# A change to a kernel

A Trainium2 kernel in raw Bass. Each change is traced through the code before it is run; then its result is given, and at the end why.

## The inputs

From the reference program:

~~~python
D_MODEL = 1024
BATCH = 1
SEQ = 256
DEPTH = 2
MLA_HEADS = 8
MLA_Q_LORA = 256
MLA_KV_LORA = 128
MLA_NOPE = 64
MLA_ROPE = 32
MLA_V = 64
MLA_WIDTH = MLA_HEADS * MLA_V
DIFF_HEADS = 4
DIFF_HEAD_DIM = 64
DIFF_WIDTH = DIFF_HEADS * 2 * DIFF_HEAD_DIM
DIFF_ROT = DIFF_HEAD_DIM // 4
ROPE_THETA = 500000.0
Q_BLOCK = 128
DEEPNORM_ALPHA = (2 * DEPTH) ** 0.25
DEEPNORM_BETA = (8 * DEPTH) ** -0.25
LN_EPS = 1e-5
RMS_EPS = 1e-6
IN_SPLITS = (MLA_Q_LORA, MLA_KV_LORA, MLA_ROPE, MLA_WIDTH,
             DIFF_WIDTH, DIFF_WIDTH, DIFF_WIDTH, DIFF_WIDTH, 2 * D_MODEL)
IN_COLS = sum(IN_SPLITS)
GRID_W = 64
CTX_LEN = 256
N_MIXERS = 2
N_HEADS = 16
N_KV_HEADS = 4
HEAD_DIM = 64
GROUP = N_HEADS // N_KV_HEADS
Q_WIDTH = N_HEADS * HEAD_DIM
KV_WIDTH = N_KV_HEADS * HEAD_DIM
WINDOW = 128
BLOCK = 128
SPAN = BLOCK + 2 * WINDOW
ROPE_BASE = 10000.0
AXIS_DIM = HEAD_DIM // 2
FOURIER_GROUPS = 4
FOURIER_GROUP_CH = D_MODEL // FOURIER_GROUPS
D_FF = 2816
N_MOD = 9
NEG_INF = -1e30
def setup_inputs(seed=0):
    out = dict(first_inputs(seed))
    for name, value in second_inputs(seed + 1).items():
        if name != "x":
            out[name + "_2"] = value
    return out
def setup_inputs(seed=0):
    import zlib
    import numpy as np
    out = dict(_drawn_inputs(seed))
    spreads = {}
    factors = {'g_q': 8.0,
     'w_q_up': 3.138,
     'g_kv': 8.0,
     'w_kv_up': 2.707,
     'diff_lambda': 3.002,
     'g_diff': 8.0,
     'w_branch_a': 2.687,
     'b_merge': 8.0,
     'mod_b_2': 4.091,
     'attn_bqkv_2': 8.0,
     'attn_sink_2': 8.0}
    for name, (base, spread) in spreads.items():
        noise = np.random.default_rng([zlib.crc32(name.encode()), seed]).standard_normal(out[name].shape)
        drawn = base * np.exp(spread * noise) if base else spread * noise
        out[name] = __import__('jax').numpy.asarray(drawn.astype(out[name].dtype))
    for name, factor in factors.items():
        out[name] = (out[name] * factor).astype(out[name].dtype)
    return out
~~~

## The kernel

This version passes the check below. Parts that the changes do not touch are left out, as marked.

~~~python
import math
from contextlib import ExitStack, contextmanager
import numpy as np
import concourse.bass as bass
from concourse import mybir
F32 = mybir.dt.float32
F32R = mybir.dt.float32r
ACT = mybir.ActivationFunctionType
ALU = mybir.AluOpType
AX = mybir.AxisListType
P = 128
TOK = 256
NT = TOK // P
D = 1024
KD = D // P
LAYERS = 2
# ... lines 17 to 22 left out
WIDE = 4608
GATE_A, Q_D, K_D, V_D, GATE_B, GATES = 0, 512, 1024, 1536, 2048, 2560
# ... lines 25 to 34 left out
FF = 2816
FC = 256
N_FC = FF // FC
KF = FF // P
N_MOD = 9
MOD_COLS = N_MOD * KD
MOD_CHUNKS = N_MOD * D // 512
CTX_CHUNKS = 5 * D // 512 // LAYERS
FGROUPS, FCH = 4, 256
FHALF = FCH // 2 + 1
RAW_SLOTS = 5
PIECE = 1024
LOAD = 2 * PIECE
RAW_PIECES = 2 * RAW_SLOTS
SPLIT_SLOTS = 6
EARLY = 2
# ... lines 51 to 56 stand in the diff
KEPT_EARLY = 2
SUM_COLS = 48
ROOM = 23600
ACC = ["acc0", "acc1", "acc2", "acc3"]
TURN = ["turn0", "turn1"]
SCORE = ["score0", "score1"]
# ... lines 63 to 69 left out
C_LAT, C_CTX, G_Q, G_KV, G_DIFF, N_SMALL = 0, KD, 2 * KD, 2 * KD + 4, 2 * KD + 6, 2 * KD + 8
class Counts:
    def __init__(self):
        self.value, self.steps = {}, {}
    def next(self, name, n=1):
        self.value[name] = self.value.get(name, 0) + n
        self.steps[name] = self.steps.get(name, 0) + n
        return self.value[name]
# ... lines 78 to 80 left out
    def loop(self, eng, times, per):
        before, steps = dict(self.value), dict(self.steps)
        with eng.Fori(0, times) as turn:
            for name, n in per.items():
                self.value[name] = before.get(name, 0) + turn * n
            yield turn
# ... lines 87 to 90 left out
            self.steps[name] = steps.get(name, 0) + times * n
def piece_part(r, i):
    at = i % LAYER_PIECES if i < LAYERS * LAYER_PIECES else 4
# ... lines 94 to 99 stand in the diff
        def sb(name, shape, dt=F32):
            return scope[0].enter_context(nc.sbuf_tensor(name, shape, dt))
        def sem(name):
            return ctx.enter_context(nc.semaphore(name))
        gate_vectors = nc.dram_tensor("gate_vectors", (N_GATES, D), F32).ap()
# ... lines 105 to 107 left out
        raw = sb("raw", [P, RAW_SLOTS, LOAD])
# ... lines 109 to 119 left out
        wide = sb("wide", [P, NT, WIDE])
# ... lines 121 to 124 left out
        lam_sum = sb("lam_sum", [P, LAYERS * 2])
# ... lines 126 to 188 left out
        ln_rows = sb("ln_rows", [P, 2, D])
        cols = sb("cols", [P, N_SMALL])
        modb = sb("modb", [P, LAYERS, MOD_COLS])
        mod_lat = sb("mod_lat", [P, LAYERS, MOD_COLS])
        mod_ctx = sb("mod_ctx", [P, MOD_COLS])
        silu_c = sb("silu_c", [P, 2 * KD])
        sink = sb("sink", [P, AH])
        neg_sink = sb("neg_sink", [P, AH])
        lam_const = sb("lam_const", [P, 2 * LAYERS])
        neg_lam = sb("neg_lam", [P, LAYERS])
# ... lines 199 to 204 left out
        inv_std = sb("inv_std", [P, NT, 2])
# ... lines 206 to 220 left out
        modb_rows = work[0:MOD_COLS, 1024:1024 + LAYERS * P].rearrange("p (l n) -> p l n", l=LAYERS)
        small_rows = work[0:N_SMALL, 1536:1536 + P]
# ... lines 223 to 227 left out
        att_out = gated[:, 0, 0:2 * TOK].rearrange("p (s q) -> p s q", s=2)
        att_scale = gated[:, 0, 2 * TOK:4 * TOK].rearrange("p (s q) -> p s q", s=2)
        att_probs = att_work[:].rearrange("p (s i t n) -> p s i t n", s=2, i=2, t=NT)
# ... lines 231 to 237 stand in the diff
        turn_hi = sem("turn_hi")
        turn_scaled = sem("turn_scaled")
        x_in = sem("x_in")
# ... lines 241 to 244 left out
        x_ready = sem("x_ready")
# ... lines 246 to 269 left out
        lam_ready = sem("lam_ready")
        lam_exp = sem("lam_exp")
        out_done = sem("out_done")
        ctx_in = sem("ctx_in")
        ctx_ready = sem("ctx_ready")
# ... lines 275 to 280 stand in the diff
        gate_in = sem("gate_in")
        k_twice_ready = sem("k_twice_ready")
        exps_ready = sem("exps_ready")
# ... lines 284 to 291 left out
        def _(sp):
            c = Counts()
            slot_at = [0]
            sp.dma_start(x[:], a["x"][0].rearrange("(t p) d -> p t d", p=P)).then_inc(x_in, 16)
            sp.dma_start(ident[:], a["ident"]).then_inc(x_in, 16)
            sp.dma_start(modb_rows, a["mod_b_2"].rearrange("l (v p) -> v l p", p=P)).then_inc(small_in, 16)
            sp.dma_start(lam_rows, a["diff_lambda"].rearrange("l a d -> (l a d)").partition_broadcast(P)).then_inc(small_in, 16)
            sp.dma_start(sink[:], a["attn_sink_2"][0].partition_broadcast(P)).then_inc(small_in, 16)
# ... lines 300 to 305 left out
            ):
                sp.dma_start(small_rows[at:at + n, :], src).then_inc(small_in, 16)
            def slot():
                n = slot_at[0]
                slot_at[0] += 1
                if n >= RAW_SLOTS:
                    sp.wait_ge(piece_done, SPLIT_SLOTS + 2 * (n - RAW_SLOTS + 1))
                return n % RAW_SLOTS
            def load(view, src):
# ... lines 315 to 322 stand in the diff
            w_in = a["w_in"].rearrange("l (k p) n -> l p k n", p=P)
            w_q = a["w_q_up"].rearrange("l (k p) (h n) -> l p k h n", p=P, h=2)
            w_kv = a["w_kv_up"].rearrange("l p (h n) -> l p h n", n=256)
# ... lines 326 to 330 left out
            for l in range(LAYERS):
# ... lines 332 to 348 left out
            w_up = a["ffn_wi_2"].rearrange("l j (k p) (h n) -> l j p k h n", p=P, h=2)
            w_down = a["ffn_wo_2"].rearrange("l j (k p) n -> l j p k n", p=P)
            w_qkv = a["attn_wqkv_2"].rearrange("l (k p) n -> l p k n", p=P)
            def ffn(l, j):
                def up(at):
                    for k in (0, 4):
# ... lines 355 to 361 stand in the diff
                for it in range(N_FC // 2):
                    for u in range(2):
                        up(bass.ds(it * (2 * FC) + FC * (u + 1), FC))
                for it in range(2):
                    for u in range(4):
                        down(bass.ds(it * 8 + 2 * u, 2))
                for k in range(16, KF, 2):
                    down(slice(k, k + 2))
# ... lines 370 to 373 left out
            ffn(0, 0)
            ffn(0, 0)
            for n in (0, 1, 2, 2):
                halves(w_qkv[0, :, :, n * 512:n * 512 + 512])
            square(a["attn_wo_2"])
            ffn(0, 1)
# ... lines 380 to 389 stand in the diff
            pool.dma_start(tables[:], a["tables"].rearrange("(t p) n -> p t n", p=P)).then_inc(consts_in, 16)
            pool.dma_start(lam_const[:], a["lam_const"]).then_inc(consts_in, 16)
            w_mod = a["mod_w_2"].rearrange("l (k p) n -> l p k n", p=P)
            def mod_load(l, at):
                for i in range(4):
                    s = i % MOD_RING
                    pool.wait_ge(mod_step, 2 * c.next("mod load"))
                    pool.dma_start(mod_raw[:, s, :, :], w_mod[l, :, 2 * i:2 * i + 2, at]).then_inc(mod_in[s], 16)
# ... lines 398 to 400 left out
            def norm_rows(gamma, beta):
                pool.dma_start(ln_rows[:, 0, :], gamma.partition_broadcast(P)).then_inc(ln_in, 16)
                pool.dma_start(ln_rows[:, 1, :], beta.partition_broadcast(P)).then_inc(ln_in, 16)
            def gate_load(mod, j, stored):
# ... lines 405 to 407 left out
                pool.dma_start(gate_vectors[n].rearrange("(p k) -> p k", k=KD), mod[:, v:v + KD]).then_inc(gate_out, 16)
# ... lines 409 to 411 left out
            with c.loop(pool, LAYERS, {"x": 2, "mod load": 24}) as l:
                pool.wait_ge(x_ready, c.next("x", 2))
                mod_load(0, bass.ds(l * (5 * 512), 512))
                for t in range(NT):
                    pool.dma_start(wide[:, t, GATES:GATES + 2 * D], a["b_merge"][l].partition_broadcast(P)).then_inc(bias_in, 16)
# ... lines 417 to 421 left out
            pool.wait_ge(x_ready, c.next("x", 2))
# ... lines 423 to 427 left out
            pool.wait_ge(x_ready, c.next("x", 2))
# ... lines 429 to 436 left out
            for u in range(AH // 2):
# ... lines 438 to 440 left out
                nc.gpsimd.tensor_tensor(xT_lo[:, u, :], att_out[:, u % 2, :], xT_hi[:, u, :].bitcast(F32), ALU.subtract).then_inc(out_split, 1)
            pool.wait_ge(x_ready, c.next("x", 2))
# ... lines 443 to 447 left out
            pool.wait_ge(x_ready, c.next("x", 2))
# ... lines 449 to 451 left out
            pool.wait_ge(x_ready, c.next("x", 2))
            norm_rows(a["ln_g_2"][1, 1], a["ln_b_2"][1, 1])
            gate_load(mod_lat[:, 1, :], 1, LAYERS + 3)
            pool.wait_ge(x_ready, c.next("x", 2))
# ... lines 456 to 458 left out
        def _(pe):
# ... lines 460 to 480 left out
            def turn(src, tile_ready=None, group_ready=None, groups=range(4), wait=(0, 0)):
                order = [(t, g) for t in range(NT) for g in groups] if tile_ready else [(t, g) for g in groups for t in range(NT)]
                banks, turn_of, after = {}, {}, []
                for t, g in order:
                    if tile_ready and g == groups[0]:
                        if wait[t]:
                            keep_busy("acc0", wait[t])
                        tile_ready()
                    if t == 0:
                        if group_ready:
                            group_ready(g)
                        b = turn_bank(g)
                        banks[g], turn_of[g] = take(b), b
                        after.append((b, c.now(b) + 1))
                    for k in range(2):
                        m = nc.tensor.transpose(banks[g][:, k * TOK + t * P:k * TOK + t * P + P], src(t, 2 * g + k), ident[:])
                    if t == NT - 1:
                        m.then_inc(full[turn_of[g]], 1)
                return after
            def x_tile():
                pe.wait_ge(x_ready, c.next("x"))
            def turn_tile(t):
                x_tile()
                after = []
# ... lines 505 to 512 left out
            def project_first(banks, kept):
                if not kept:
                    keep_busy("score0", 2)
                slots, after = [], [turn_tile(0)]
# ... lines 517 to 575 left out
            def keep_busy(b, n):
                landed(b)
                for _ in range(n):
                    nc.tensor.matmul(bank[b][:, 0:P], ident[:], ones[:], start=True, stop=True)
# ... lines 580 to 601 left out
            for l in range(LAYERS):
                m = nc.tensor.transpose(dst[:, l * MOD_COLS:(l + 1) * MOD_COLS], modb_rows[:, l, :],
                                        ident[0:MOD_COLS, 0:MOD_COLS])
            m.then_inc(full[b], 1)
            b = next_turn()
# ... lines 607 to 614 stand in the diff
                        b = next_turn()
                        dst = take(b)
                        for i, f in enumerate(tiles):
# ... lines 618 to 621 left out
                project(ACC[0:2], 4, n=LOW, after=after)
# ... lines 623 to 712 left out
                for h in range(HEADS):
                    ready = c.now(SCORE[h % 2]) + 1
# ... lines 715 to 717 left out
                    pe.wait_ge(moved[SCORE[h % 2]], ready)
# ... lines 719 to 742 left out
                after = turn(lambda t, k: wide[:, t, GATE_A + k * P:GATE_A + k * P + P], groups=range(2))
# ... lines 744 to 754 left out
                after = turn(merged, group_ready=merged_half, groups=range(2))
                after += turn(merged, lambda: pe.wait_ge(merged_ready, c.next("merged")), groups=range(2, 4))
# ... lines 757 to 760 left out
            def ffn(after, mods, then=None, kept=False, by_tile=True):
# ... lines 762 to 780 left out
                last = turn_hidden(0)
# ... lines 782 to 789 left out
                for k in range(KF - 4):
                    if k == 4 and then:
                        after = then()
# ... lines 793 to 796 left out
                pe.wait_ge(moved[last], last_at)
# ... lines 798 to 810 left out
            def turn_x(wait=(0, 0)):
                return turn(lambda t, k: x[:, t, k * P:k * P + P], x_tile, wait=wait)
# ... lines 813 to 815 left out
            def attention(after):
                for n in range(3):
                    if n == 2:
                        ctx_turned = turn(lambda t, k: ctx_x[:, t, k * P:k * P + P], lambda: pe.wait_ge(ctx_ready, c.next("ctx")))
# ... lines 820 to 885 left out
                project(ACC[0:2], 4, ready=lambda i: pe.wait_ge(out_split, 2 * i + 2))
                project_by_tile(ACC[2:4])
            def fourier():
                after = [turn_tile(0)]
# ... lines 890 to 904 left out
                after = []
# ... lines 906 to 918 left out
            after = turn_x(wait=(0, 6))
            keep_busy("acc0", 5)
            after = ffn(after, True, turn_ctx_in, by_tile=False)
            after = ffn(after, True, turn_x, by_tile=False)
            attention(after)
            ffn(None, True)
            ffn(None, True, kept=True)
            fourier()
            ffn(None, False)
        @block.scalar
        def _(act):
            c = Counts()
            split_at, turn_at = [0], [0]
            def split(n=1):
                for _ in range(n):
# ... lines 934 to 941 stand in the diff
            def filled(b):
                act.wait_ge(full[b], c.next(b))
                return bank[b]
            def products(n):
                act.wait_ge(piece_done, c.next("piece", n) + SPLIT_SLOTS)
            def step(i):
                i.then_inc(act_step, 1)
                act.wait_ge(act_step, c.next("step"))
# ... lines 950 to 954 left out
            def turn_plain(hi, groups=range(4), scale=1.0):
                for g in groups:
                    src = filled(turn_bank(g))
                    nc.scalar.activation(hi[:, 2 * g:2 * g + 2, :].rearrange("p k n -> p (k n)"), src[:],
                                         ACT.Copy, scale=scale).then_inc(turn_hi, 1)
            def turn_by_feature(g, scales, place):
                src = filled(turn_bank(g))
                for i, (scale, shift) in enumerate(scales):
                    at = slice(i * TOK, i * TOK + TOK)
                    if shift is None:
                        m = nc.scalar.activation(place[:, at], src[:, at], ACT.Copy, scale=scale)
                    else:
                        m = nc.scalar.activation(place[:, at], src[:, at], ACT.Identity, bias=shift, scale=scale)
                m.then_inc(turn_scaled, 1)
            b = next_turn()
# ... lines 970 to 979 stand in the diff
            def norm_root(x=x, ahead=LEAD, then=None):
                if ahead:
                    split(EARLY)
                for t in range(NT):
                    act.wait_ge(mean_ready, c.next("mean"))
                    step(nc.scalar.activation(squares[:, t, :], x[:, t, :], ACT.Square, bias=neg_mean[:, t:t + 1],
                                              accum_out=square_sum[:, t:t + 1]))
                    nc.scalar.activation(inv_std[:, t, 0:1], square_sum[:, t:t + 1], ACT.Sqrt, bias=eps[:], scale=1.0 / D).then_inc(std_ready, 1)
                    if t == 0 and ahead:
                        split(2)
                    if t == 0 and then:
# ... lines 991 to 999 stand in the diff
                    if function != ACT.Copy:
                        nc.scalar.preload_act_table(function)
# ... lines 1002 to 1006 left out
                chunk(ACC[2:4], lambda t: wide[:, t, GATE_A:GATE_A + 512], ACT.Silu)
# ... lines 1008 to 1016 left out
                for n in range(4):
# ... lines 1018 to 1020 left out
                    chunk(ACC[n % 2 * 2:n % 2 * 2 + 2], lambda t: wide[:, t, Q_D + 512 * n:Q_D + 512 * n + 512],
                          ACT.Silu if Q_D + 512 * n == GATE_B else ACT.Copy)
                split(3)
                products(4)
                for half in range(2):
                    for t in range(NT):
# ... lines 1027 to 1032 stand in the diff
                for half in range(2):
                    for t in range(NT):
                        nc.scalar.activation(k_a[:, t, 4 * half:4 * half + 4, 0:NOPE], kv(half, t)[:, :, 0:NOPE], ACT.Copy).then_inc(k_moved, 1)
                c.next("acc3 moved", 4)
                for u in range(12):
                    b = turn_bank(u % 4)
                    if u % 2 == 0:
                        dst, width = (qkT[0:QK, 2 * u:2 * u + 2, :], QK) if u < 8 else (qkdT[:, 2 * (u - 8):2 * (u - 8) + 2, :], P)
                        nc.scalar.activation(dst.rearrange("p h n -> p (h n)"), filled(b)[0:width, :], ACT.Copy).then_inc(moved[b], 1)
                    else:
                        c.next(b)
                for half in range(2):
                    for t in range(NT):
                        nc.scalar.activation(v_a[:, t, half * 256:half * 256 + 256].rearrange("p (h n) -> p h n", n=DV),
                                             kv(half, t)[:, :, NOPE:NOPE + DV], ACT.Copy).then_inc(moved[ACC[2 * half + t]], 1)
# ... lines 1048 to 1058 left out
                def move_probs(h):
                    b = next_turn()
                    nc.scalar.activation(probsT[:, h % 2, :, :].rearrange("p k q -> p (k q)"), filled(b)[:], ACT.Copy).then_inc(moved[b], 1)
# ... lines 1062 to 1111 left out
            def turn_tile(mod, j, t):
                act.wait_ge(moved["score1"], c.now("score1") + 1)
                for half in range(2):
                    g = 2 * t + half
                    src, place = filled(turn_bank(g)), places[(g + 2) % 4]
                    for i in range(4):
                        at, k = slice(i * P, i * P + P), 4 * half + i
# ... lines 1119 to 1121 left out
            def ffn(src, mods, then=None, end=(LEAD, None), early=0):
                def chunk(half, n=4):
                    split(n)
                    products(4)
                    for t in range(NT):
                        nc.scalar.activation(silu_g[:, half, t, :], bank[ACC[2 * half + t]][:, FC:2 * FC], ACT.Silu).then_inc(silu_done, 1)
                def turn_hidden(k):
                    src = filled(next_turn())
                    nc.scalar.activation(hT_hi[:, k, :].rearrange("p k n -> p (k n)"), src[:], ACT.Copy).then_inc(turn_hi, 1)
                chunk(0, 4 - early)
                for it in range(N_FC // 2):
                    chunk(1)
                    turn_hidden(bass.ds(it * 4, 2))
                    chunk(0)
                    turn_hidden(bass.ds(it * 4 + 2, 2))
                turn_hidden(slice(KF - 2, KF))
                nc.scalar.preload_act_table(ACT.Sqrt)
                split(5)
                if then:
                    turn_modulated(*then)
                split(KF - 5 - LEAD)
                c.next("piece", KF)
                norm_root(src, *end)
                if mods:
                    c.next("score1")
            def attention(end):
# ... lines 1148 to 1151 left out
                for u in range(8):
                    b = turn_bank(u % 4)
                    if u not in ATT_MOVES_DVE:
                        dst = qT[:, 2 * u:2 * u + 2, :] if u < 4 else kT[:, u % 2 * 2:u % 2 * 2 + 2, (u - 4) // 2 * TOK:(u - 4) // 2 * TOK + TOK]
                        nc.scalar.activation(dst, filled(b)[:].rearrange("p (h n) -> p h n", h=2), ACT.Copy).then_inc(moved[b], 1)
                    else:
                        c.next(b)
                def exps(h):
# ... lines 1160 to 1163 left out
                    nc.scalar.activation(sink_exp[:, h, :], att_neg[:, h, :], ACT.Exp, bias=sink[:, h:h + 1]).then_inc(exps_ready, 1)
                def move_probs(u, i):
                    c.next(att_turn(u, 2 * i))
                    b = att_turn(u, 2 * i + 1)
                    nc.scalar.activation(att_probsT[:, i, :, 1, :], filled(b)[:].rearrange("p (k q) -> p k q", k=4), ACT.Copy).then_inc(moved[b], 1)
                def move_scale(u):
                    b = att_turn(u, 4)
                    nc.scalar.activation(att_scale[:, u % 2, :], filled(b)[:, 0:TOK], ACT.Copy).then_inc(moved[b], 1)
# ... lines 1172 to 1188 left out
            def fourier(end):
                for g in range(4):
                    c.next(turn_bank(g))
                for t in range(NT):
                    for g in range(FGROUPS):
                        b = ACC[g]
                        if g % 2 == 0:
                            nc.scalar.activation(spectrum[:, t, g, :], filled(b)[:, 0:2 * FHALF], ACT.Copy).then_inc(moved[b], 1)
# ... lines 1197 to 1221 left out
        def _(dve):
# ... lines 1223 to 1228 left out
            nc.vector.memset(free[:, len(BANKS):len(BANKS) + 1], 0.0).then_inc(x_ready, 2)
# ... lines 1230 to 1232 left out
            def split(n=1):
                for _ in range(n):
                    i = split_at[0]
                    split_at[0] += 1
                    dve.wait_ge(hi_ready, c.next("split"))
                    nc.vector.tensor_tensor(piece_part(w_lo[:, i % RAW_PIECES, :], i),
                                            piece_part(raw[:, i // 2 % RAW_SLOTS, i % 2 * PIECE:(i % 2 + 1) * PIECE], i),
                                            piece_part(w_hi[:, i % SPLIT_SLOTS, :], i).bitcast(F32), ALU.subtract).then_inc(lo_ready, 1)
            def step(i):
                i.then_inc(dve_step, 1)
                dve.wait_ge(dve_step, c.next("step"))
            def filled(b):
                dve.wait_ge(full[b], c.next(b))
                return bank[b]
# ... lines 1247 to 1256 left out
            def turn_plain(hi, lo, groups=range(4), scale=1.0, splits=False):
                for g in groups:
# ... lines 1259 to 1262 left out
                    nc.vector.scalar_tensor_tensor(out=sl(lo), in0=bank[b][:], scalar=scale, in1=sl(hi).bitcast(F32),
                                                   op0=ALU.mult, op1=ALU.subtract).then_inc(moved[b], 1)
                    if splits:
                        split_after(g)
            def turn_scaled_group(g, hi, lo, place):
# ... lines 1268 to 1272 left out
                nc.vector.tensor_tensor(lo, src, hi.bitcast(F32), ALU.subtract).then_inc(moved[b], 1)
            def rotate(src, heads, cos, sin, half):
# ... lines 1275 to 1277 left out
                nc.vector.tensor_tensor(r0, src, cos.unsqueeze(1).to_broadcast([P, heads, w]), ALU.mult)
                for i in range(2):
                    m = nc.vector.tensor_tensor(r1[:, :, i * half:i * half + half], src[:, :, (1 - i) * half:(1 - i) * half + half],
                                                sin[:, i * half:i * half + half].unsqueeze(1).to_broadcast([P, heads, half]), ALU.mult)
                step(m)
                return nc.vector.tensor_tensor(src, r0, r1, ALU.add)
            dve.wait_ge(consts_in, 32)
            dve.wait_ge(small_in, 16 * 8)
            pairs = lam_rows.rearrange("p (a b d) -> p a b d", b=2, d=DD)
# ... lines 1287 to 1296 stand in the diff
                dve.wait_ge(moved[b], 2)
            for j in range(3):
# ... lines 1299 to 1305 stand in the diff
                    nc.vector.scalar_tensor_tensor(out=neg_mean[:, t:t + 1], in0=x_sum[:, t, 0:1], scalar=x_sum[:, t, 1:2],
                                                   in1=mean_factor[:], op0=ALU.add, op1=ALU.mult).then_inc(mean_ready, 1)
                    if t == NT - 1 and before_end:
                        before_end()
                    dve.wait_ge(mean_ready, c.next("mean"))
                    nc.vector.scalar_tensor_tensor(out=scratch(t), in0=x[:, t, :], scalar=neg_mean[:, t:t + 1], in1=ln_rows[:, 0, :],
                                                   op0=ALU.add, op1=ALU.mult)
                    if t == NT - 1 and at_root:
# ... lines 1314 to 1321 stand in the diff
                s = k // 2 % MOD_RING
                if k % 2 == 0:
                    dve.wait_ge(mod_in[s], 16 * c.next(f"mod_in{s}"))
                w = mod_raw[:, s, k % 2, :]
                for run, end, done, name, at, free_at in ((acc_ctx[:, 0, :], acc_ctx[:, 1, :], ctx_step, "mod_ctx", C_CTX, 1),
# ... lines 1327 to 1329 left out
                    by = silu_c[:, at + k:at + k + 1]
# ... lines 1331 to 1344 left out
            def mod_store(l, at, ctx_too):
                src = filled("score1")
                if ctx_too:
                    nc.vector.tensor_tensor(mod_ctx[:, at], src[:, 4:8], modb[:, l, at], ALU.add)
                nc.vector.tensor_tensor(mod_lat[:, l, at], src[:, 0:4], modb[:, l, at], ALU.add).then_inc(moved["score1"], 1)
            def mods_stored():
                nc.vector.memset(free[:, 0:1], 0.0).then_inc(mods_ready, 1)
            def kept_store(l, j):
# ... lines 1353 to 1361 stand in the diff
                split_and_mod(8, range(8), True)
                dve.wait_ge(low_sq_ready, c.next("low_sq"))
                nc.vector.tensor_scalar(low_inv[:, 0:2], low_sq[:, 0:2], 1.0 / Q_LORA, RMS_EPS, ALU.mult, ALU.add)
                nc.vector.tensor_scalar(low_inv[:, 2:4], low_sq[:, 2:4], 1.0 / KV_LORA, RMS_EPS, ALU.mult, ALU.add).then_inc(low_var, 1)
                for t in range(NT):
                    m = rotate(low[:, t, LOW - ROPE:LOW].unsqueeze(1), 1, mla_cos[:, t, :], mla_sin[:, t, :], ROPE // 2)
                    step(m)
                dve.wait_ge(low_std, c.next("low_std"))
                step(nc.vector.reciprocal(low_inv[:], low_inv[:]))
# ... lines 1371 to 1375 left out
                ctx_chunk = lambda n: (0, bass.ds(l * (4 * CTX_CHUNKS) + 4 * n, 4), True)
# ... lines 1377 to 1407 left out
                for u in range(12):
                    b = turn_bank(u % 4)
                    if u % 2:
                        dst, width = (qkT[0:QK, 2 * u:2 * u + 2, :], QK) if u < 8 else (qkdT[:, 2 * (u - 8):2 * (u - 8) + 2, :], P)
                        nc.vector.tensor_copy(dst.rearrange("p h n -> p (h n)"), filled(b)[0:width, :]).then_inc(moved[b], 1)
# ... lines 1413 to 1416 left out
                def maxima(h, banks, scale):
# ... lines 1418 to 1423 left out
                    nc.vector.tensor_scalar(neg_max[:, h, 0:n], row_max[:, h, 0:n], -scale, None, ALU.mult).then_inc(max_ready, 1)
                def gate_values(h):
                    src = filled(ACC[h % 2])
                    for t in range(NT):
                        gate = wide[:, t, GATE_A + h * DV:GATE_A + h * DV + DV]
                        m = nc.vector.scalar_tensor_tensor(out=gate, in0=src[:, t * DV:t * DV + DV], scalar=row_inv[:, h, t:t + 1],
                                                           in1=gate, op0=ALU.mult, op1=ALU.mult)
                    m.then_inc(moved[ACC[h % 2]], 1)
                gate_at = [0]
                def move_gates(n):
                    gate_at[0] += n
                    at = gate_at[0] // 4 - 1
                    if at == (gate_at[0] - n) // 4 - 1:
                        return
                    products(4)
                    for t in range(NT):
# ... lines 1440 to 1445 stand in the diff
                    if h + 1 < HEADS:
                        maxima(h + 1, [SCORE[(h + 1) % 2]], MLA_SCALE)
                    split(HEAD_PIECES[h])
                    move_gates(HEAD_PIECES[h])
                    mod_feature((h + 3) % KD, True)
# ... lines 1451 to 1453 left out
                    step(nc.vector.reciprocal(row_inv[:, h, 0:NT], row_sum[:, h, 0:NT]))
# ... lines 1455 to 1487 left out
                nc.vector.tensor_scalar(diff_inv[:], diff_sq[:], 1.0 / (2 * DD), DIFF_EPS, ALU.mult, ALU.add).then_inc(diff_var, 1)
# ... lines 1489 to 1501 left out
                def gate_branch(branch, n, t):
                    b = ACC[2 * n + t]
                    of = wide[:, t, GATES + branch * D + n * 512:GATES + branch * D + n * 512 + 512]
                    nc.vector.scalar_tensor_tensor(out=of, in0=of, scalar=1.0, in1=bank[b][:],
                                                   op0=ALU.add, op1=ALU.mult).then_inc(moved[b], 1)
# ... lines 1507 to 1536 left out
                def add(t, n):
# ... lines 1538 to 1541 left out
                def update(t):
# ... lines 1543 to 1546 left out
                    add(t, 1)
                    b = ACC[2 + t]
                    dve.wait_ge(moved[b], c.next(b + " moved") + 1)
                products(4)
                for t in range(NT):
                    add(t, 0)
# ... lines 1553 to 1559 stand in the diff
                    sl = lambda r: r[:, 2 * g:2 * g + 2, :].rearrange("p k n -> p (k n)")
                    turn_scaled_group(g, sl(hi), sl(lo), places[g])
                    if splits:
                        split_after(g)
            def turn_tile(t, halves=range(2)):
                for half in halves:
                    sl = lambda r: r[:, 4 * half:4 * half + 4, t * P:t * P + P]
                    turn_scaled_group(2 * t + half, sl(xT_hi), sl(xT_lo), places[(2 * t + half + 2) % 4])
            def modulate_tile(t):
                lat = mod_lat[:, 1, :]
# ... lines 1570 to 1583 left out
            def post_norm(x, ready, factor, last_pieces, rows=32, first_half=None, last=False, **splits):
                dve.wait_ge(gate_in, 16 * c.next("gate"))
                def gate(t, n):
                    at, b = slice(n * 512, n * 512 + 512), ACC[2 * n + t]
                    by_chunk = lambda r: r.rearrange("q (k p) -> q k p", p=P)
                    row = gate_row[:].rearrange("q (p k) -> q k p", k=KD)[:, 4 * n:4 * n + 4, :]
                    nc.vector.scalar_tensor_tensor(out=by_chunk(gated[:, t, at]), in0=by_chunk(bank[b][:]), scalar=factor, in1=row,
                                                   op0=ALU.mult, op1=ALU.mult).then_inc(moved[b], 1)
                def add(t, n):
                    at, b = slice(n * 512, n * 512 + 512), ACC[2 * n + t]
# ... lines 1594 to 1604 left out
                def update(t):
# ... lines 1606 to 1618 left out
            def ffn(x, ready, mod, j, mods=None, rows=32, then=False, end={}, early=0):
                def chunk(half, features=(), n=4, into=None):
                    for i in range(n):
                        split()
                        if features:
                            mod_feature(features[i], False, into)
                    for t in range(NT):
                        b = ACC[2 * half + t]
                        dve.wait_ge(silu_done, c.next("silu_done"))
                        nc.vector.tensor_tensor(hidden[:, half, t, :], bank[b][:, 0:FC], silu_g[:, half, t, :], ALU.mult).then_inc(moved[b], 1)
                def turn_hidden(k):
                    b = next_turn()
                    c.next(b)
                    dve.wait_ge(turn_hi, c.next("hi"))
                    sl = lambda r: r[:, k, :].rearrange("p k n -> p (k n)")
                    nc.vector.tensor_tensor(sl(hT_lo), bank[b][:], sl(hT_hi).bitcast(F32), ALU.subtract).then_inc(moved[b], 1)
                chunk(0, n=4 - early)
                for it in range(N_FC // 2):
                    kept = mod_kept[:].rearrange("p m n -> p (m n)")[:, bass.ds(it * 512, 512)]
                    chunk(1, range(0, 4) if mods else (), into=kept)
                    turn_hidden(bass.ds(it * 4, 2))
                    chunk(0, range(4, 8) if mods else (), into=kept)
                    turn_hidden(bass.ds(it * 4 + 2, 2))
                turn_hidden(slice(KF - 2, KF))
                acc_uses(6, 5)
                split_and_mod(5, range(5) if mods else ())
                if then:
                    turn_modulated(splits=False)
                split_and_mod(3, range(5, 8) if mods else (), into=mod_kept[:, MOD_KEPT - 1, :])
                split(KF - 8 - LEAD)
                c.next("piece", 4 * N_FC)
                post_norm(x, ready, 0.5, KF, rows, **end)
                if mods:
                    kept_store(*mods)
            def attention():
# ... lines 1654 to 1669 left out
                for n in range(3):
# ... lines 1671 to 1682 left out
                    for t in range(NT):
                        b = ACC[(0 if n % 2 == 0 else 2) + t]
                        nc.vector.tensor_tensor(qkv[:, t, n * 512:n * 512 + 512], bank[b][:], qkv_bias[:, n * 512:n * 512 + 512], ALU.add).then_inc(moved[b], 1)
# ... lines 1686 to 1694 left out
                for t in range(NT):
                    b = ACC[2 + t]
                    nc.vector.tensor_tensor(ctx_kv[:, t, :], bank[b][:], qkv_bias[:, AH * AD:], ALU.add).then_inc(moved[b], 1)
# ... lines 1698 to 1702 left out
                for u in range(8):
                    b = turn_bank(u % 4)
                    if u in ATT_MOVES_DVE:
                        dst = kT[:, u % 2 * 2:u % 2 * 2 + 2, (u - 4) // 2 * TOK:(u - 4) // 2 * TOK + TOK]
                        nc.vector.tensor_copy(dst, filled(b)[:].rearrange("p (h n) -> p h n", h=2)).then_inc(moved[b], 1)
# ... lines 1708 to 1710 left out
                def maxima(h):
                    for t in range(NT):
                        b = ATT_SCORE[h % 2][t]
                        nc.vector.tensor_tensor_reduce(out=att_probs[:, h // 2 % 2, h % 2, t, :], in0=filled(b)[:], in1=band[:, t, :], scale=1.0,
                                                       scalar=-3.0e38, op0=ALU.add, op1=ALU.max, accum_out=att_max[:, h, t:t + 1]).then_inc(moved[b], 1)
# ... lines 1716 to 1719 left out
                    nc.vector.tensor_scalar(att_neg[:, h, :], att_max[:, h, :], -ATT_SCALE, neg_sink[:, h:h + 1], ALU.mult, ALU.min).then_inc(max_ready, 1)
# ... lines 1721 to 1724 left out
                def move_probs(u, i):
                    b = att_turn(u, 2 * i)
                    nc.vector.tensor_copy(att_probsT[:, i, :, 0, :], filled(b)[:].rearrange("p (k q) -> p k q", k=4)).then_inc(moved[b], 1)
# ... lines 1728 to 1730 left out
                def scale_out(u):
                    if u > 1:
                        dve.wait_ge(out_split, u - 1)
                    nc.vector.tensor_tensor(att_out[:, u % 2, :], filled(ATT_OUT)[:, 0:TOK], att_scale[:, u % 2, :], ALU.mult).then_inc(out_scaled, 1)
# ... lines 1735 to 1754 left out
            def fourier():
                for t in range(NT):
                    for g in range(FGROUPS):
# ... lines 1758 to 1760 left out
                        if g % 2:
                            nc.vector.tensor_copy(spectrum[:, t, g, :], filled(b)[:, 0:2 * FHALF]).then_inc(moved[b], 1)
# ... lines 1763 to 1769 left out
                post_norm(x, x_ready, 1.0, 4, first_half=lambda: products(4), **by_tile)
            c.next("acc0 moved", LAYERS * 14)
            turn_modulated()
            at_once = dict(between=split, before_end=lambda: split(LEAD - EARLY - 1))
            ffn(x, x_ready, mod_lat[:, 0, :], 0, mods=(0, 2), then=True, end=at_once)
            ffn(ctx_x, ctx_ready, mod_ctx, 0, mods=(1, 0), rows=0, then=True, end=at_once)
            attention()
            second_tile()
            ffn(x, x_ready, mod_lat[:, 0, :], 2, mods=(1, 1), end=by_tile)
            second_tile()
# ... lines 1780 to 1786 stand in the diff
    cos, sin = np.cos(angle), np.sin(angle)
    return np.concatenate([cos, cos], 1), np.concatenate([-sin, sin], 1)
def shape_constants():
    at = np.arange(TOK)
    parts = [*rope(ROPE // 2, at, 500000.0, ROPE // 2), *rope(DROT // 2, at, 500000.0, DROT // 2)]
    row, col = (rope(AD // 4, p, 10000.0, AD // 2) for p in (at // 64, at % 64))
    parts += [np.concatenate([row[0], col[0]], 1), np.concatenate([row[1], col[1]], 1)]
    lam = np.array([0.8 - 0.6 * math.exp(-0.3 * l) for l in range(LAYERS)])
    near = np.abs(at[:, None] - at[None, :]) <= WINDOW
    band = np.concatenate([np.where(near, 0.0, -1e30), np.zeros((TOK, TOK))], 1)
    turn = 2.0 * np.pi * (at[:, None] * at[None, :] % TOK) / TOK
    dft = np.cos(turn), np.sin(turn)
    return {
# ... lines 1800 to 1804 left out
        "lam_const": np.tile(np.concatenate([lam, 1.0 - lam])[None, :], (P, 1)).astype(np.float32),
# ... lines 1806 to 1809 left out
def kernel(**inputs):
# ... lines 1811 to 1814 left out
    rows = np.arange(D).reshape(FGROUPS, 2, P)
# ... lines 1816 to 1824 left out
~~~

## The check

Each version is built for the chip and then run in the instruction-level simulator with its race detector on. The run must end, and the outputs must be finite and agree with the reference within bounds. A version can fail by a data race, a semaphore race, a deadlock, NaN or inf, wrong values, a read of memory that it has not written, or a refusal by the build. The simulator fills memory that was never written with NaN and refuses most reads of bytes that still belong to an earlier tile.

## Change 1, to the kernel above

~~~diff
--- before.py
+++ after.py
@@ -51,6 +51,7 @@
 LEAD = SPLIT_SLOTS - 1
 LAYER_PIECES = 64
 MOD_RING = 2
+STAGE_PIECES = [4 * N_FC + KF, 4 * N_FC + KF, 24, 4 * N_FC + KF, 4 * N_FC + KF, 8, 4 * N_FC + KF]
 BRANCH_FEATURES = [(3, 4), (5, 6), (7,), ()]
 N_GATES = 7
 MOD_KEPT = 3 * D // 512
@@ -94,6 +95,13 @@
     if at < 4:
         return r.rearrange("p (k n) -> p k n", k=2)[:, :, 0:LOW]
     return r[:, 0:384 if 24 <= at < 28 else 256 if 28 <= at < 32 else PIECE]
+def by_columns(i):
+    i -= LAYERS * LAYER_PIECES
+    for stage in STAGE_PIECES:
+        if i < stage:
+            break
+        i -= stage
+    return 0 <= i < 4 * N_FC and stage == 4 * N_FC + KF
 def program(nc, a, out):
     with ExitStack() as ctx:
         scope = [ctx]
@@ -231,7 +239,7 @@
         att_probsT = ctx_x[:].rearrange("p i (k t q) -> p i k t q", k=4, t=NT)
         full = {b: sem(b + "_full") for b in BANKS}
         moved = {b: sem(b + "_moved") for b in BANKS}
-        raw_in = [sem(f"raw_in{s}") for s in range(RAW_SLOTS)]
+        raw_in = [sem(f"raw_in{s}") for s in range(2 * RAW_SLOTS)]
         hi_ready = sem("hi_ready")
         lo_ready = sem("lo_ready")
         piece_done = sem("piece_done")
@@ -275,6 +283,7 @@
         att_in = sem("att_in")
         band_in = sem("band_in")
         dft_in = sem("dft_in")
+        silu_ready = sem("silu_ready")
         silu_done = sem("silu_done")
         mods_ready = sem("mods_ready")
         gate_out = sem("gate_out")
@@ -315,8 +324,8 @@
                 s = slot()
                 dst = view(raw[:, s, :])
                 half = dst.shape[1] // 2
-                for rows in (slice(0, half), slice(half, 2 * half)):
-                    sp.dma_start(dst[:, rows, :], src[:, rows, :]).then_inc(raw_in[s], 16)
+                for i, rows in enumerate((slice(0, half), slice(half, 2 * half))):
+                    sp.dma_start(dst[:, rows, :], src[:, rows, :]).then_inc(raw_in[2 * s + i], 16)
             def halves(src, n=512):
                 for k in (0, 4):
                     load(lambda r: r.rearrange("p (k n) -> p k n", k=4)[:, :, 0:n], src[:, k:k + 4, :])
@@ -355,7 +364,7 @@
                         s = slot()
                         dst = raw[:, s, :].rearrange("p (k h n) -> p k h n", k=4, h=2)
                         for h in range(2):
-                            sp.dma_start(dst[:, :, h, :], w_up[l, j, :, k:k + 4, h, at]).then_inc(raw_in[s], 16)
+                            sp.dma_start(dst[:, :, h, :], w_up[l, j, :, k:k + 4, h, at]).then_inc(raw_in[2 * s + h], 16)
                 def down(at):
                     load(two(D), w_down[l, j, :, at, :])
                 up(slice(0, FC))
@@ -380,10 +389,10 @@
             ffn(1, 0)
             square(a["fourier_wo_2"])
             ffn(1, 1)
-            for t in range(NT):
-                sp.wait_ge(x_ready, NT * 4 * LAYERS + t + 1)
-                sp.dma_start(out[0, t * P:t * P + P, :], x[:, t, :]).then_inc(out_done, 16)
-            sp.wait_ge(out_done, 16 * NT)
+            for i, (t, at) in enumerate(((0, slice(0, D)), (1, slice(0, D // 2)), (1, slice(D // 2, D)))):
+                sp.wait_ge(x_ready, NT * 4 * LAYERS + i + 1)
+                sp.dma_start(out[0, t * P:t * P + P, at], x[:, t, at]).then_inc(out_done, 16)
+            sp.wait_ge(out_done, 16 * (NT + 1))
         @block.gpsimd
         def _(pool):
             c = Counts()
@@ -607,8 +616,8 @@
             m = nc.tensor.transpose(take(b)[:, 0:N_SMALL], small_rows, ident[0:N_SMALL, 0:N_SMALL])
             m.then_inc(full[b], 1)
             for l in range(LAYERS):
-                after = turn(lambda t, k: x[:, t, k * P:k * P + P], x_tile, wait=(0, 6))
-                keep_busy("acc0", 5)
+                after = turn(lambda t, k: x[:, t, k * P:k * P + P], x_tile, wait=(0, 6 if l else 0))
+                keep_busy("acc0", 5 if l else 2)
                 def turn_latents():
                     pe.wait_ge(low_ready, c.next("low"))
                     for tiles in (range(2), range(2, 3)):
@@ -934,8 +943,11 @@
                     i = split_at[0]
                     split_at[0] += 1
                     s = i // 2 % RAW_SLOTS
-                    if i % 2 == 0:
-                        act.wait_ge(raw_in[s], 32 * c.next(f"raw{s}"))
+                    if not by_columns(i):
+                        act.wait_ge(raw_in[2 * s + i % 2], 16 * c.next(f"raw{2 * s + i % 2}"))
+                    elif i % 2 == 0:
+                        for h in range(2):
+                            act.wait_ge(raw_in[2 * s + h], 16 * c.next(f"raw{2 * s + h}"))
                     act.wait_ge(piece_done, c.next("split"))
                     nc.scalar.activation(piece_part(w_hi[:, i % SPLIT_SLOTS, :], i), piece_part(raw[:, s, i % 2 * PIECE:(i % 2 + 1) * PIECE], i),
                                          ACT.Copy).then_inc(hi_ready, 1)
@@ -970,10 +982,7 @@
             nc.scalar.activation(modb[:].rearrange("p l v -> p (l v)"), filled(b)[:, 0:LAYERS * MOD_COLS],
                                  ACT.Copy).then_inc(moved[b], 1)
             b = next_turn()
-            step(nc.scalar.activation(cols[:], filled(b)[:, 0:N_SMALL], ACT.Copy))
-            nc.scalar.activation(silu_c[:], cols[:, 0:2 * KD], ACT.Silu).then_inc(moved[b], 1)
-            act.wait_ge(lam_ready, 1)
-            nc.scalar.activation(lam_sum[:], lam_sum[:], ACT.Exp).then_inc(lam_exp, 1)
+            nc.scalar.activation(cols[:], filled(b)[:, 0:N_SMALL], ACT.Copy).then_inc(moved[b], 1)
             def inverse_root(ready, name, value, done):
                 act.wait_ge(ready, c.next(name))
                 nc.scalar.activation(value, value, ACT.Sqrt).then_inc(done, 1)
@@ -991,9 +1000,12 @@
                         then()
                 if ahead:
                     split(ahead - EARLY - 2)
-            split(LEAD)
+            split(EARLY)
             for l in range(LAYERS):
                 turn_plain(xT_hi)
+                if l == 0:
+                    split(LEAD - EARLY)
+                    nc.scalar.activation(silu_c[:], cols[:, 0:2 * KD], ACT.Silu).then_inc(silu_ready, 1)
                 c.next("score1", 4)
                 def chunk(banks, dst, function=ACT.Copy):
                     split(4)
@@ -1027,6 +1039,9 @@
                         b = ACC[2 * half + t]
                         nc.scalar.activation(q_a[:, t, half * 384:half * 384 + 384], bank[b][:, 0:384], ACT.Copy).then_inc(moved[b], 1)
                 nc.scalar.preload_act_table(ACT.Exp)
+                if l == 0:
+                    act.wait_ge(lam_ready, 1)
+                    nc.scalar.activation(lam_sum[:], lam_sum[:], ACT.Exp).then_inc(lam_exp, 1)
                 split(FIRST_SPLITS)
                 products(4)
                 kv = lambda half, t: bank[ACC[2 * half + t]][:].rearrange("p (h n) -> p h n", n=NOPE + DV)
@@ -1287,10 +1302,6 @@
             step(nc.vector.tensor_tensor(lam_prod, pairs[:, :, 0, :], pairs[:, :, 1, :], ALU.mult))
             nc.vector.reduce_sum(lam_sum[:], lam_prod, axis=AX.X).then_inc(lam_ready, 1)
             nc.vector.tensor_scalar(neg_sink[:], sink[:], -1.0, None, ALU.mult)
-            dve.wait_ge(lam_exp, 1)
-            e = lam_sum[:].rearrange("p (l a) -> p l a", a=2)
-            step(nc.vector.tensor_tensor(neg_lam[:], e[:, :, 1], e[:, :, 0], ALU.subtract))
-            step(nc.vector.tensor_tensor(neg_lam[:], neg_lam[:], lam_const[:, 0:LAYERS], ALU.subtract))
             for b in TURN:
                 c.next(b)
                 next_turn()
@@ -1299,7 +1310,7 @@
                 v = modb[:, :, (3 * j + 1) * KD:(3 * j + 2) * KD]
                 m = nc.vector.tensor_scalar(v, v, 1.0, None, ALU.add)
             step(nc.vector.tensor_tensor(diff_gain[:], cols[:, G_DIFF:G_DIFF + LAYERS], lam_const[:, LAYERS:2 * LAYERS], ALU.mult))
-            def layer_norm(update, scratch, x=x, ready=x_ready, rows=32, between=None, before_end=None, at_root=None):
+            def layer_norm(update, scratch, x=x, ready=x_ready, rows=32, between=None, before_end=None, at_root=None, end_halves=1):
                 dve.wait_ge(ln_in, c.next("ln", rows))
                 for t in range(NT):
                     update(t)
@@ -1314,8 +1325,11 @@
                         at_root()
                     dve.wait_ge(std_ready, c.next("std"))
                     step(nc.vector.reciprocal(inv_std[:, t, 1:2], inv_std[:, t, 0:1]))
-                    nc.vector.scalar_tensor_tensor(out=x[:, t, :], in0=scratch(t), scalar=inv_std[:, t, 1:2], in1=ln_rows[:, 1, :],
-                                                   op0=ALU.mult, op1=ALU.add).then_inc(ready, 1)
+                    n = end_halves if t == NT - 1 else 1
+                    for i in range(n):
+                        at = slice(i * D // n, (i + 1) * D // n)
+                        nc.vector.scalar_tensor_tensor(out=x[:, t, at], in0=scratch(t)[:, at], scalar=inv_std[:, t, 1:2], in1=ln_rows[:, 1, at],
+                                                       op0=ALU.mult, op1=ALU.add).then_inc(ready, 1)
                     if t == 0 and between:
                         between()
             def mod_feature(k, ctx_too, into=mod_sum_lat[:]):
@@ -1353,9 +1367,14 @@
                 at = slice(3 * j * KD, 3 * j * KD + 4 * MOD_KEPT)
                 nc.vector.tensor_tensor(mod_lat[:, l, at], filled("score1")[:, 0:4 * MOD_KEPT], modb[:, l, at], ALU.add).then_inc(moved["score1"], 1)
                 mods_stored()
-            split(EARLY + 1)
+            split(EARLY)
             for l in range(LAYERS):
+                if l:
+                    split()
                 turn_plain(xT_hi, xT_lo, splits=True)
+                if l == 0:
+                    split()
+                    dve.wait_ge(silu_ready, 1)
                 for i, src in enumerate((cols[:, bass.ds(2 * l + G_Q, 1)], cols[:, bass.ds(2 * l + G_Q + 1, 1)],
                                          cols[:, bass.ds(l + G_KV, 1)], diff_gain[:, bass.ds(l, 1)])):
                     nc.vector.tensor_copy(gains[:, i:i + 1], src)
@@ -1440,6 +1459,11 @@
                         gate = wide[:, t, GATES + at * 512:GATES + at * 512 + 512]
                         nc.vector.tensor_tensor(gate, bank[ACC[2 + t]][:], gate, ALU.add).then_inc(moved[ACC[2 + t]], 1)
                 maxima(0, SCORE[0:1], MLA_SCALE)
+                if l == 0:
+                    dve.wait_ge(lam_exp, 1)
+                    e = lam_sum[:].rearrange("p (l a) -> p l a", a=2)
+                    step(nc.vector.tensor_tensor(neg_lam[:], e[:, :, 1], e[:, :, 0], ALU.subtract))
+                    step(nc.vector.tensor_tensor(neg_lam[:], neg_lam[:], lam_const[:, 0:LAYERS], ALU.subtract))
                 dve.wait_ge(bias_in, c.next("bias", 16 * NT))
                 c.next("piece", 32)
                 for h in range(HEADS):
@@ -1553,7 +1577,7 @@
                 mod_store(*ctx_chunk(3))
                 split(EARLY)
                 mod_feature(7, True)
-                layer_norm(update, lambda t: wide[:, t, 0:D], between=split, at_root=lambda: mod_store(*ctx_chunk(4)))
+                layer_norm(update, lambda t: wide[:, t, 0:D], at_root=lambda: mod_store(*ctx_chunk(4)))
                 mods_stored()
             def turn_modulated(splits=True, hi=xT_hi, lo=xT_lo):
                 for g in range(4):
@@ -1780,7 +1804,7 @@
             ffn(x, x_ready, mod_lat[:, 1, :], 0, mods=(1, 2), end=dict(between=split, before_end=lambda: modulate_tile(0)))
             fourier()
             second_tile()
-            ffn(x, x_ready, mod_lat[:, 1, :], 2, end=dict(last=True))
+            ffn(x, x_ready, mod_lat[:, 1, :], 2, end=dict(last=True, end_halves=2))
 def rope(n, positions, base, dims):
     freq = (np.float32(base) ** (-np.arange(0, dims, dims // n, dtype=np.float32) / np.float32(dims))).astype(np.float32)
     angle = (positions.astype(np.float32)[:, None] * freq[None, :]).astype(np.float32)
~~~

### Trace

1. The hunks, in diff order.
 - `STAGE_PIECES` is a new list: 66, 66, 24, 66, 66, 8, 66 (`N_FC` = 11, `KF` = 22).
 - `by_columns(i)` classifies pieces past the first 128.
 - `raw_in` goes from 5 to 10 semaphores. `silu_ready` is new.
 - `load` and `up` give each half-load its own semaphore, `raw_in[2*s+i]` or `raw_in[2*s+h]`.
 - The output leaves in three DMAs on `x_ready` and `out_done`.
 - On PE the filler matmuls at `l == 0` drop to wait (0, 0) and `keep_busy("acc0", 2)`.
 - ACT `split` waits on the new semaphores.
 - ACT makes `silu_c` and the Exp of `lam_sum` later, and its initial `split(LEAD)` becomes `split(EARLY)` plus `split(LEAD - EARLY)`.
 - DVE computes `neg_lam` later.
 - `layer_norm` gains `end_halves`.
 - DVE splits change: the initial `EARLY + 1` becomes `EARLY`, with one more before `turn_plain` (`l` = 1) or after it (`l` = 0). `between=split` goes from the layers' `layer_norm`.
 - The last `ffn` gets `end_halves=2`.

2. Does `by_columns` match the loads? An `up` chunk makes 2 loads of 2 pieces, and 11 chunks give 44 = `4 * N_FC`. `down` makes 11 loads, 22 pieces, so an FFN is 66. For attention, four `halves` give 8 loads, 16 pieces, and a 1024x1024 `square` gives 8 more: 24. Fourier's `square` gives 8. The call order ffn, ffn, attention, ffn, ffn, square, ffn fits the list. At i = 128 the offset is 0 and the stage 66: true. At i = 172 the offset is 44: false, a `down` piece. At i = 260 the stage is 24: false. For i < 128, `0 <= i` fails. The classes agree.

3. Can a piece be read before its half lands? For `halves`, rows 0:2 of four 512-wide rows fill elements 0 to 1023, which is piece 0. For `two(D)`, row 0 is piece 0. A column load puts h = 0 and h = 1 interleaved across both pieces, and there the even piece waits on both semaphores while the odd one follows in ACT's program. Every load raises each of its two semaphores by 16 once, and every pair of pieces advances each counter by one, so the thresholds stay 16 times the use count. The views of the `w_q` and `w_kv` loads are left out.

4. Could two DMAs share one semaphore in flight, which the Trainium skill's DMA page warns about? Slot reuse waits `SPLIT_SLOTS + 2 * (n - RAW_SLOTS + 1)` on `piece_done`. For n = 5 that is 6 + 2, both pieces of load 0 finished, and ACT waited for each DMA before those pieces. One DMA per semaphore is in flight.

5. The output thresholds: `x_ready` starts with 2, the two layers add 4, and five later norms on x (ffn, attention, ffn, ffn, fourier) add 10, giving 16 = `NT * 4 * LAYERS`. The final norm gives 17 for tile 0, then 18 and 19 for the halves of tile 1. SP waits 17, 18, 19 and sends matching slices; `out_done` reaches 48 = `16 * (NT + 1)`. The half slices are 0:512 and 512:1024. How `post_norm` passes `end_halves` on is left out; `**splits` is where it goes.

6. PE: `if wait[t]` skips the filler for zero, and the remaining `keep_busy` comes later than the old first one, so `ident` and `ones` gain no earlier reader.

7. ACT: the copy into `cols` now raises `moved[b]` with no `step`, and the Silu reads `cols`. Is that read ordered? The Silu stands after `turn_plain(xT_hi)`, whose `filled(turn_bank(g))` needs PE's `take` of that bank, and `take` on the reused turn bank follows the copy's `moved`. In tile order `turn` opens all four groups before tile 1, so `turn_bank` names four banks; the body of `turn_bank` is left out, so that it includes the cols bank is read from use only. DVE reads `cols` after `moved[b]` is 2, which now comes from the copy itself.

8. Who reads `silu_c`? `mod_feature` on DVE. `dve.wait_ge(silu_ready, 1)` stands before the `gains` copies and before `split_and_mod(8, ...)`. The Silu is past ACT's `split(3)`, which needs only raw data and `piece_done`, initially covered by the six slots. DVE's `split()` before that wait needs hi piece 5 at most, which ACT issues first. With four banks, ACT's `turn_plain` does not need DVE's later groups, so no cycle is seen there.

9. `lam_exp`: DVE raises `lam_ready` early. ACT runs the Exp after moving q, before `split(FIRST_SPLITS)`. DVE waits `lam_exp` only after `maxima(0, ...)`, whose scores come later. The two subtractions are each followed by `step`, so `neg_lam` is complete before anything after it on DVE.

10. DVE split counts. Let S be the splits inside one turn through `split_after` over four groups (body left out, used alike by `turn_plain` and `turn_modulated`). Before the change, each boundary had `EARLY + 1` = 3 plus S: the start had `split(EARLY + 1)`, and each layer's end had `split(EARLY)` and one `between=split`. `LEAD` is 5, and `at_once` performs 1 + 2 beyond `EARLY`, reaching 5 without a turn's splits, so S = 2 is what balances it.

11. After the change:
 - Start, l = 0: 2, then S, then the `split()` under `if l == 0`: 5.
 - End of l = 0 into l = 1: 2, no `between`, then the `split()` under `if l:`, then S: 5.
 - End of l = 1 into the first FFN: 2, no `between`, then `turn_modulated()` with S: 4.

 Is the missing split made up after the loop? The lines run `c.next("acc0 moved", LAYERS * 14)`, `turn_modulated()`, `at_once = ...`, `ffn(...)`, with no extra `split`, and this `ffn` takes the default `early=0`. DVE is one piece short from there.

12. What does one short do? In the first FFN DVE splits 44 in its chunks, then 5 + 3 + (22 - 8 - 5) = 17. With a lead of 5 that totals 66, all its pieces; with 4 it totals 65. Chunks themselves still proceed: after four splits the lead is 8 and chunk 0 needs pieces 0 to 3. At `post_norm` the FFN's last piece has no `w_lo`, so its `lo_ready` increment is missing.

13. Does it resolve? ACT's count still gives 5 at each boundary, so only DVE lags. If `post_norm` waits for the `down` products before its own `split(EARLY)` (those lines are left out), DVE waits for PE while PE waits for `lo_ready` of piece 65, which DVE issues only later. If a split precedes that wait, the shortage carries on through every stage, since `split_at` never catches up. In the final FFN there are no next pieces: 65 of 66 are split and the last `lo_ready` never comes. PE cannot finish the last `down` products, the final norm never runs, and SP waits for `x_ready` for ever.

14. Could it give wrong values instead? DVE's piece index is sequential, so each `w_lo` is right but late. PE's wait itself is among the left-out lines; `lo_ready` exists for it. A hang is the result either way.

15. Ranking: the semaphore split, output halves, Silu and lambda moves close. The removed `between=split` is replaced for l = 1 only by `if l: split()`, and nothing replaces it at the exit of the loop. That shortage holds on every schedule, so the forecast is a hang, at the first FFN's `post_norm` or at the latest in the last one. The remaining doubt is the unseen body of `split_after`.

Verdict before the run: it deadlocks (chance of passing: 10 in 100).

### Result

The version deadlocked.

~~~text
DeadlockException: Deadlock detected!
simulate(): machine quiescent with 58 timeline(s) still parked — deadlock:
  core 0 I-12418: parked on SemWait { wait: SyncWait { sync_type: semaphore, id: 160, ant_name: Some("mean_ready"), wait_mode: sem_ge_imm, wait_value: Some(17), wait_reg: None }, receive_overhead_ns: 8 }
  core 0 I-15991: parked on SemWait { wait: SyncWait { sync_type: semaphore, id: 159, ant_name: Some("first_done"), wait_mode: sem_ge_imm, wait_value: Some(11), wait_reg: None }, receive_overhead_ns: 7 }
[cut]
~~~

## Trying a fix

Step 11 found it, with step 13's last-FFN branch: mean_ready >= 17 is the final norm's tile 0, after 16 counts from eight norms. The lines for first_done >= 11 are left out. One DVE split must return between the layer loop and turn_modulated(), mirroring `if l: split()`.

~~~diff
--- before.py
+++ after.py
@@ -1794,4 +1794,5 @@
                 post_norm(x, x_ready, 1.0, 4, first_half=lambda: products(4), **by_tile)
             c.next("acc0 moved", LAYERS * 14)
+            split()
             turn_modulated()
             at_once = dict(between=split, before_end=lambda: split(LEAD - EARLY - 1))
~~~

DVE again enters the first FFN with 2 + 1 + 2 = 5 pieces and can split all 66 of every later FFN. ACT has issued its five leading pieces by the end of the norm, so the added hi_ready wait should close no cycle. The old run came as far as the last FFN without a race report. What it hid is the final norm in halves and its three stores, whose printed counts agree; the different timing is a small further risk. Chance of passing: 88 in 100.

The patched version passed the check.

The run confirms that one added `split()` removes the deadlock and that the halved final norm and the three stores pass. The patch cures the fault and gives up no part of the change; the patched version was not run on a chip. "must return between the layer loop and turn_modulated()" is too strong: `between=split` in layer 1's `layer_norm` alone would also supply it. The last 2 of "2 + 1 + 2" rest on `split_after`, left out.

## Why change 1 failed

The deciding rule is in the code: ACT's `hi_ready` and DVE's `lo_ready` count the same weight pieces, so DVE must split as many as ACT. Before the change, `between=split` in each layer's `layer_norm` supplied the piece on every way out of a layer, the last included. The missing instruction is absent from the program, so by the code a chip would hang too (not run).

The trace in hindsight. The forecast of a hang was right. Steps 10 to 13 decided it. Step 13 left two places open, the first FFN's `post_norm` or the last FFN; the wait for `mean_ready` 17 settles the last, so the earlier norms passed with the shortage. Step 10's S = 2 was inferred from the balance because the body of `split_after` is left out, and steps 7 and 13 rested partly on unseen lines (`turn_bank`, `post_norm`). PE's wait for the last `lo_ready` is also left out and is not among the messages shown, so that link of the hang is inferred from the counts and from the patch. The patched version, with 5 at each boundary, passed, which agrees with S = 2. No second fault showed.

To carry over. When a change moves one engine's share of a piece-by-piece pipeline across a loop boundary, total its pieces on entry, between trips and on exit, and compare each with the other engine's. A guard such as `if l:` covers entry to later trips but not the way out.
